# A change to a kernel

A Trainium2 kernel in raw Bass. Each change is traced through the code before it is run; then its result is given, and at the end why.

## The inputs

From the reference program:

~~~python
D_MODEL = 1024
BATCH = 1
SEQ = 256
DEPTH = 1
M_HEADS = 4
M_HEAD_DIM = 128
M_WIDTH = M_HEADS * M_HEAD_DIM
M_CONV = 4
M_CHUNK = 64
A_HEADS = 8
A_HEAD_DIM = 64
A_WIDTH = A_HEADS * A_HEAD_DIM
MOBA_BLOCK = 256
MOBA_TOPK = 3
Q_BLOCK = 64
ROPE_THETA = 10000.0
D_FF = ((8 * D_MODEL + 3 * 256 - 1) // (3 * 256)) * 256
N_MOD = 6
IN_SPLITS = (M_WIDTH, M_WIDTH, M_WIDTH, M_WIDTH, M_HEADS, M_HEADS, A_WIDTH, A_WIDTH, A_WIDTH, D_MODEL, D_MODEL)
D_IN = 4 * M_WIDTH + 2 * M_HEADS + 3 * A_WIDTH + 2 * D_MODEL
F_GATE_OFFSET = 4 * M_WIDTH + M_HEADS
RMS_EPS = 1e-6
POOL_WINDOWS = (2, 4, 8, 16)
N_POOL_GROUPS = len(POOL_WINDOWS)
POOL_GROUP_DIM = D_MODEL // 8
POOL_WIDTH = N_POOL_GROUPS * POOL_GROUP_DIM
SSD_WIDTH = D_MODEL
SSD_HEAD_DIM = 64
SSD_HEADS = SSD_WIDTH // SSD_HEAD_DIM
SSD_GROUPS = 2
HEADS_PER_GROUP = SSD_HEADS // SSD_GROUPS
SSD_STATE = 128
SSD_CONV = 4
SSD_CHUNK = 128
CONV_DIM = SSD_WIDTH + 2 * SSD_GROUPS * SSD_STATE
PEER_HEADS = 8
D_KEY = 256
def setup_inputs(seed=0):
    out = dict(first_inputs(seed))
    for name, value in second_inputs(seed + 1).items():
        if name != "x":
            out[name + "_2"] = value
    return out
def setup_inputs(seed=0):
    import zlib
    import numpy as np
    out = dict(_drawn_inputs(seed))
    spreads = {}
    factors = {'ada_b': 2.704,
     'norm1_g': 8.0,
     'norm2_g': 7.099,
     'conv_b': 64.0,
     'm_norm_g': 8.0,
     'norm_mix_2': 6.003,
     'norm_ffn_2': 22.064,
     'pool_b_2': 8.0,
     'pool_scale_2': 3.61,
     'conv_b_2': 21.836,
     'd_skip_2': 200.0,
     'ssd_norm_2': 36.118,
     'norm_final_2': 25.711}
    for name, (base, spread) in spreads.items():
        noise = np.random.default_rng([zlib.crc32(name.encode()), seed]).standard_normal(out[name].shape)
        drawn = base * np.exp(spread * noise) if base else spread * noise
        out[name] = jnp.asarray(drawn.astype(out[name].dtype))
    for name, factor in factors.items():
        out[name] = (out[name] * factor).astype(out[name].dtype)
    return out
~~~

## The kernel

This version passes the check below. Parts that the changes do not touch are left out, as marked.

~~~python
from contextlib import ExitStack, contextmanager
import concourse.bass as bass
from concourse import mybir
F32 = mybir.dt.float32
F32R = mybir.dt.float32r
I32 = mybir.dt.int32
U32 = mybir.dt.uint32
ALU = mybir.AluOpType
ACT = mybir.ActivationFunctionType
AX = mybir.AxisListType
P = 128
T = 256
NT = T // P
D = 1024
KC = D // P
MH, MD = 4, 128
AH, AD = 8, 64
FF = 2816
FC = FF // P
CONV = 4
SH, SP = 16, 64
SG = 2
POOLS = (2, 4, 8, 16)
# ... lines 24 to 30 stand in the diff
LOWEST = -3.0e38
LATE = 64
EARLY = LATE - 16
MAGIC = 12582912.0
TWO_PI = (6.28125, 0.0019350051879882812, 3.0199157663446432e-07)
PI_BELOW = 3.1415925
Z_MO, Z_GA, Z_GB, Z_N = 8, 12, 20, 28
TOK_BLOCKS = 4
COLS = {}
for _name, _width in (
    ("ada_b", 48), ("norm1", 8), ("norm2", 8), ("normf", 8), ("b_feat", Z_N), ("conv_w", 32), ("conv_b", 8),
    ("m_norm", 4), ("ada_b2", 48), ("norm_mix", 8), ("norm_ffn", 8), ("norm_final", 8), ("pool_b", 4),
    ("pool_scale", 4), ("conv_w2", 48), ("conv_b2", 12), ("d_skip", 8), ("ssd_norm", 8), ("b_i", 1), ("b_f", 1),
    ("dt_bias", 1), ("a_log", 1), ("inv_freq", 32),
):
    COLS[_name] = (sum(w for _, w in COLS.values()), _width)
NCOLS = sum(w for _, w in COLS.values())
STREAM = (("tok", 16), ("gates", 1), ("feat", 28), ("proj", 8), ("wout", 8), ("gateup", 44), ("down", 22),
          ("dt", 1), ("win2", 24), ("wout2", 12), ("query", 16), ("expert_down", 128), ("expert_up", 128))
UNITS = sum(n for _, n in STREAM)
# ... lines 51 to 61 stand in the diff
DVE_LAST = 127
MIX_FIRST = 152
GROUP = 4
GATE_BANKS = 3
IOTA_BANK = 3
def starts(stages):
    at, n = {}, 0
# ... lines 69 to 71 left out
    return at
A_AT, D_AT = starts(RING_A), starts(RING_D)
BESIDE_Z = {8: ("qkT", 0), 9: ("qkT", 2), 10: ("qkT", 4), 11: ("qkT", 6), 17: ("probsT", 0), 18: ("probsT", 2),
            19: ("probsT", 4), 20: ("probsT", 6), 21: ("attn", 0), 22: ("attn", 2)}
MIXER_BANKS = {}
for _u in range(2 * MH, Z_N):
    MIXER_BANKS["z", _u] = A_AT["mixers"] + len(MIXER_BANKS)
# ... lines 79 to 88 stand in the diff
        self.loop = None
    def value(self, back=0):
        return self.n - back if self.loop is None else self.loop + (self.n - back)
@contextmanager
def repeat(eng, times, per):
    before = {c: c.n for c in per}
    with eng.Fori(0, times) as i:
# ... lines 96 to 103 left out
        self.eng, self.sem, self.count = eng, sem, Count()
# ... lines 105 to 108 left out
class Fill:
    def __init__(self, pe, psum, ready, drained):
        self.pe, self.psum, self.ready, self.drained, self.count = pe, psum, ready, drained, Count()
    def bank(self):
        n = self.count.n
        self.count.n += 1
        assert n >= BANKS or self.count.loop is None
        if n >= BANKS:
            self.pe.wait_ge(self.drained, self.count.value(BANKS))
        return self.psum[:, n % BANKS, :]
    def full(self, ins):
        ins.then_inc(self.ready, 1)
class Empty:
    def __init__(self, eng, psum, ready, drained):
        self.eng, self.psum, self.ready, self.drained, self.count = eng, psum, ready, drained, Count()
    def bank(self):
        n = self.count.n
        self.count.n += 1
        self.eng.wait_ge(self.ready, self.count.value())
        return self.psum[:, n % BANKS, :]
    def free(self, ins, settle=False):
        ins.then_inc(self.drained, 1)
        if settle:
            self.eng.wait_ge(self.drained, self.count.value())
def two_mixers_program(nc, x, c, c_2, pos, cols_in, bias_tok, pool_w, keys, ada, ada2, gates, tok, feat, proj,
                       wout, gateup, down, dt, win2, wout2, query, expert_down, expert_up, out):
    with ExitStack() as ctx:
        def sb(name, shape, dt=F32):
            return ctx.enter_context(nc.sbuf_tensor(name, shape, dt))
        sems = {}
        def sem(name):
            if name not in sems:
                sems[name] = ctx.enter_context(nc.semaphore(name))
            return sems[name]
        psA = ctx.enter_context(nc.psum_tensor("psA", [P, BANKS, 512], F32))
# ... lines 144 to 187 left out
        ADA_SLOTS = 4
# ... lines 189 to 224 left out
        after = ADA_SLOTS * D + 2 * D
        keysT = part(arena, after, 16, NK)
        z2T = part(arena, after + 2048, 24, T)
        at = after + 2048 + 24 * T
        xbcT = part(arena, at, XBC, T)
        at += XBC * T
        mixT = part(arena, at, MIXC, T)
        at += MIXC * T
        xs_tok = part(arena, at, NT, D)
        at += NT * D
        cbT = part(arena, at, SG, 3 * P)
        at += SG * 3 * P
        ssd_w = part(arena, at, 4, 3 * P)
        at += 4 * 3 * P
        xn2 = part(arena, at, KC, T)
        at += KC * T
        pool_wt = part(arena, at, NPOOL, P)
        at += NPOOL * P
        assert at <= 28672
        PADDED = T + 16
        pool_a = part(arena, at, NPOOL, PADDED)
        at += NPOOL * PADDED
        pool_b = part(arena, at, NPOOL, PADDED)
        at += NPOOL * PADDED
        inv_t = part(arena, at, 2, T)
# ... lines 250 to 253 left out
        mix_hi, mix_lo = split_in("mix", ADA_SLOTS * D + 4096, MIXC)
# ... lines 255 to 280 left out
        rinv = sb("rinv", [P, T])
        rms = sb("rms", [P, T])
# ... lines 283 to 285 left out
        scores = part(arena, 28672, NT, 2 * QH, NK)
# ... lines 287 to 293 left out
        picksT = part(late, 0, 3, T)
# ... lines 295 to 302 left out
        GROUPS = 2
# ... lines 304 to 306 left out
        def col(name, j=0, n=1, parts=P):
            a, w = COLS[name]
            assert j + n <= w
            return cols[0:parts, a + j:a + j + n]
# ... lines 311 to 315 left out
        a_ready, a_drained = sem("a_ready"), sem("a_drained")
        d_ready, d_drained = sem("d_ready"), sem("d_drained")
        block = ctx.enter_context(nc.Block())
        @block.sync
        def _(sp):
# ... lines 321 to 324 left out
            sp.dma_start(c_row[:, 0, :], c.broadcast_to([P, D])).then_inc(sem("c_in"), 16)
            sp.dma_start(bias_rows[0:TOK_BLOCKS, 0:512], bias_tok[:, :]).then_inc(sem("bias_in"), 16)
            units, adas = Count(), Count()
            def load(src, width=1024):
                n = units.n
                units.n += 1
                if n >= SLOTS:
                    v = 2 * (n - SLOTS) + 2
                    sp.wait_ge(lo_ready, v if units.loop is None else units.loop * 2 + v)
                dst = raw[:, n % SLOTS * 1024:(n % SLOTS + 1) * 1024]
                if width < 1024:
                    dst = dst.rearrange("p (a n) -> p a n", n=width)
                sp.dma_start(dst, src).then_inc(raw_full[n % SLOTS], 16)
# ... lines 338 to 343 left out
            def stream(src, n, beside=None):
                turns, rest = divmod(n, 4)
                with repeat(sp, turns, {units: 4, adas: 4} if beside else {units: 4}) as i:
                    for j in range(4):
                        load(src(i * 4 + j))
                        if beside:
                            load_ada(beside(i * 4 + j))
                for j in range(turns * 4, n):
                    load(src(j))
# ... lines 353 to 365 left out
            for u in range(Z_N):
# ... lines 367 to 369 left out
                if u == 12:
                    sp.dma_start(c_row[:, 1, :], c_2.broadcast_to([P, D])).then_inc(sem("c_in"), 16)
# ... lines 372 to 379 left out
            for u in range(4):
                load(gateup[u])
            for i in range(5):
                for j in range(8):
                    load(gateup[i * 8 + (j + 4)])
                    if j % 2 == 1:
                        load_ada(ada2[i * 4 + j // 2])
                    if j % 4 == 3:
                        load_ada(ada2[i * 2 + (j // 4 + 20)])
            stream(lambda u: down[u], 8, lambda u: ada[u + 40])
            stream(lambda u: down[u + 8], 8, lambda u: ada2[u + 30])
            for j in range(6):
                load(down[16 + j])
# ... lines 393 to 402 stand in the diff
                if u % 2 == 1:
                    load_ada(ada2[u // 2 + 40])
            stream(lambda u: expert_down[u], 128)
            stream(lambda u: expert_up[:, u, :], 128)
            for k in range(KC // 2):
                sp.wait_ge(sem("y_ready"), 2 * k + 2)
                sp.dma_start(out[:, 2 * k:2 * k + 2, :], mT[:, 2 * k:2 * k + 2, :]).then_inc(sem("out_stored"), 16)
            sp.wait_ge(sem("out_stored"), 16 * (KC // 2))
        @block.gpsimd
        def _(pool):
# ... lines 413 to 433 left out
            def sum_heads():
                for k in range(1, KC // 2):
                    pool.wait_ge(sem("y_squares"), k + 1)
                    own(nc.gpsimd.tensor_tensor(xn2[:, 0:2, :], xn2[:, 0:2, :], xn2[:, 2 * k:2 * k + 2, :], ALU.add))
                nc.gpsimd.tensor_tensor(xn2[:, 0, :], xn2[:, 0, :], xn2[:, 1, :], ALU.add).then_inc(sem("y_sums"), 1)
# ... lines 439 to 449 left out
        def _(act):
            A = Empty(act, psA, a_ready, a_drained)
            own = Own(act, sem("act_own"))
            def silu_c(k):
                act.wait_ge(sem("c_in"), 16 * (k + 1))
                nc.scalar.activation(c_row[:, k, :], c_row[:, k, :], ACT.Silu).then_inc(sem("c_act"), 1)
            act.wait_ge(sem("bias_in"), 16)
            rows = slice(0, TOK_BLOCKS)
            nc.scalar.copy(bias_hi[rows, :], bias_rows[rows, 0:512]).then_inc(sem("bias_hi"), 1)
            halves = Count()
            def next_stage():
                next_stage.n += 1
            next_stage.n = 0
            def split_half():
                n = halves.n
                halves.n += 1
                if n >= SLOTS:
                    act.wait_ge(half_used, halves.value(SLOTS) + next_stage.n)
# ... lines 468 to 472 left out
            def split(n_units=1):
                for _ in range(2 * n_units):
                    split_half()
            def table_of_roots():
                nc.scalar.activation(one_root, eps[:, 0:1], ACT.Sqrt)
            def square(src, sq, j, n, ready, signal):
                act.wait_ge(*ready)
                nc.scalar.activation(sq[:, j:j + n, :], src[:, j:j + n, :], ACT.Square,
                                     scale=D ** -0.5).then_inc(sem(signal), 1)
            def squares(src, sq, ready, signal="sq_ready"):
                for k in range(KC // 2):
                    square(src, sq, 2 * k, 2, ready(k), signal)
            def roots_of(name):
                if name == "ssq_both":
                    A.count.n += 1
                    act.wait_ge(a_ready, A_AT[name] + 1)
# ... lines 489 to 518 left out
            act.wait_ge(d_ready, D_AT["ssq1"] + 1)
            nc.scalar.activation(rms[:, :], psD[:, D_AT["ssq1"] % BANKS, 0:T], ACT.Sqrt,
                                 bias=eps[:, 0:1]).then_inc(d_drained, 1)
            act.wait_ge(sem("angles"), 1)
            nc.scalar.activation(trig[:, 0:2, :, :], trig[:, 0:2, :, :], ACT.Sin).then_inc(sem("trig"), 1)
            def first_h(j):
# ... lines 525 to 532 left out
                nc.scalar.copy(h_hi[:, j, :], xn[:, j, :]).then_inc(sem("h_hi"), 1)
# ... lines 534 to 555 left out
            def qk_bias(j):
# ... lines 557 to 560 left out
                nc.scalar.activation(b[:, T:2 * T], b[:, 0:T], ACT.Identity,
                                     bias=col("b_feat", j)).then_inc(sem("qk_biased"), 1)
# ... lines 563 to 570 left out
            def m_silu(first):
                for j in range(first, first + 4):
                    act.wait_ge(d_drained, D_AT["qk"] + j + 1)
                    nc.scalar.activation(convT[:, j, :], convT[:, j, :], ACT.Silu,
                                         bias=col("conv_b", j)).then_inc(sem("m_qk"), 1)
            def softmax_exp(first):
                act.wait_ge(sem("nmx"), first // 4 + 1)
# ... lines 578 to 589 left out
            def z_sigmoid(a, b):
                act.wait_ge(a_drained, MIXER_BANKS["z", b - 1] + 1)
# ... lines 592 to 596 left out
            def upper_ym():
                for j in range(MH):
                    act.wait_ge(d_drained, D_AT["ymT"] + j + 1)
                    nc.scalar.copy(y_hi[:, j, :], ymT[:, j, :]).then_inc(sem("y_hi"), 1)
# ... lines 601 to 607 left out
            for u in range(8, Z_N):
# ... lines 609 to 611 left out
                if u in BESIDE_Z:
                    step, first = BESIDE_Z[u]
# ... lines 614 to 628 left out
            def upper_m(j):
                act.wait_ge(sem("merged"), j + 1)
                nc.scalar.copy(h_hi[:, j, :], mT[:, j, :]).then_inc(sem("m_hi"), 1)
# ... lines 632 to 638 left out
            for j in range(KC):
                if j < KC - 1:
                    split(1)
                square(xT[:, :, :], xn, j, 1, (d_drained, D_AT["wout"] + j + 1), "x_squared")
            split(1)
            norm_modulated("ssq2", xn, mods[:, 0, 3 * KC:4 * KC])
            def f_upper(j):
                act.wait_ge(d_drained, j + (D_AT["up"] + 1))
                nc.scalar.copy(f_hi[:, j, :], fT[:, j, :]).then_inc(sem("f_hi"), 1)
# ... lines 648 to 659 left out
            for at, n, src in ((0, T, mask_st[:, :]), (T, P, mask_st[:, 0:P])):
                nc.scalar.copy(mask_r[:, at:at + n], src).then_inc(sem("decay_consts"), 1)
            nc.scalar.copy(ident_r, ident[:, :]).then_inc(sem("decay_consts"), 1)
# ... lines 663 to 670 left out
            squares(xT[:, :, :], xn2, lambda k: (d_drained, D_AT["down"] + k + 1))
# ... lines 672 to 676 left out
            nc.scalar.activation(a_col[0:SH, 0:1], col("a_log", parts=SH), ACT.Exp).then_inc(sem("a_exp"), 1)
            log1p_exp(1)
            def xbc_silu(j):
                act.wait_ge(d_drained, D_AT["xbc"] + j + 1)
                nc.scalar.activation(xbcT[:, j, :], xbcT[:, j, :], ACT.Silu,
                                     bias=col("conv_b2", j)).then_inc(sem("xbc"), 1)
            split(8)
            for j in range(2):
                xbc_silu(j)
            act.wait_ge(sem("dt_rows"), 1)
            for at, n in ((0, 0), (T, P)):
                nc.scalar.copy(u_rows[0:SH, at:at + T - n], r_u[0:SH, n:T]).then_inc(sem("u_upper"), 1)
            for j in range(2, XBC - 2, 2):
# ... lines 690 to 725 stand in the diff
                act.wait_ge(sem("ssd_normed"), j - NPOOL + 1)
                upper_mix(j)
                if j in (5, 7, 9):
                    split(1)
            split(6)
            squares(xT[:, :, :], xn2, lambda k: (d_drained, D_AT["wout2"] + k + 1))
            split(1)
            norm_modulated("ssq_ffn", xn2, mods[:, 1, 3 * KC:4 * KC])
            next_stage()
            for j in range(2 * QH):
                split(1)
                b = A.bank()
                if j >= 4:
                    act.wait_ge(d_ready, D_AT["scores"] + j - 4 + 1)
                A.free(nc.scalar.copy(xn2[:, j % 4, :], b[:, 0:T]))
            act.wait_ge(d_drained, D_AT["scores"] + 2 * QH)
# ... lines 742 to 758 left out
            for j in range(P - LATE + EARLY, P, 2):
                nc.scalar.copy(arena[:, j * T:(j + 2) * T],
                               ones[:, :].unsqueeze(1).broadcast_to([P, 4, P])).then_inc(sem("last_ones"), 1)
# ... lines 762 to 768 left out
            def u_upper(j, slot):
                nc.scalar.copy(u_hi[:, slot, :], U[:, j, :]).then_inc(sem("u_hi"), 1)
# ... lines 771 to 775 left out
            act.wait_ge(a_drained, A_AT["experts"] + P)
# ... lines 777 to 783 left out
            for h in range(2):
                act.wait_ge(sem("y_banks"), 2 * h + 1)
                nc.scalar.copy(y_tok[:, 0, h * HALF:(h + 1) * HALF], psA[:, 2 * h, :]).then_inc(sem("y_first"), 1)
            squares(xT[:, :, :], U[:, 0:KC, :], lambda k: (sem("x_final"), k + 1))
            roots_of("ssq_final")
        @block.vector
        def _(dve):
            Dr = Empty(dve, psD, d_ready, d_drained)
# ... lines 792 to 799 left out
            def ada_block(which, j, c=None):
# ... lines 801 to 805 left out
                V.scalar_tensor_tensor(out=ada_ring[:, s, :], in0=ada_ring[:, s, :], scalar=1.0,
                                       in1=c_row[:, which, :] if c is None else c, op0=ALU.mult, op1=ALU.mult,
                                       accum_out=mods[:, which, bass.ds(j, 1)]).then_inc(ada_used, 1)
# ... lines 809 to 817 left out
            def ada_bias(which, lo, hi, bias, blocks):
                dve.wait_ge(ada_used, blocks)
                own(V.tensor_tensor(mods[:, which, lo * KC:hi * KC], mods[:, which, lo * KC:hi * KC],
                                    col(bias, lo * KC, (hi - lo) * KC), ALU.add))
            def gains(which, k, vec, name):
                own(V.scalar_tensor_tensor(out=scale_cols[:, k, :], in0=mods[:, which, vec * KC:(vec + 1) * KC],
                                           scalar=1.0, in1=col(name, 0, KC), op0=ALU.add, op1=ALU.mult))
            def diagonal(dst, root_cols, inverse_cols, signal):
                own(V.reciprocal(inverse_cols, root_cols))
                for t in range(NT):
                    V.tensor_scalar(dst[:, t, :], ident[:, :], inverse_cols[:, t:t + 1], None,
# ... lines 829 to 837 stand in the diff
                return psA[:, A_AT[name] % BANKS, T:2 * T]
            def scaled(dst, src, gain, inverse, signal):
                for j in range(KC):
                    V.scalar_tensor_tensor(out=dst[:, j, :], in0=src[:, j, :], scalar=gain[:, j:j + 1],
                                           in1=inverse, op0=ALU.mult, op1=ALU.mult).then_inc(sem(signal), 1)
            def norm_modulated(name, xn_, gain, shift):
                inverse = inverse_root(name)
                for j in range(KC + 1):
                    if j < KC:
                        V.scalar_tensor_tensor(out=xn_[:, j, :], in0=xT[:, j, :], scalar=gain[:, j:j + 1],
                                               in1=inverse, op0=ALU.mult,
# ... lines 849 to 855 left out
                if name == "ssq_both":
                    dve.sem_inc(a_drained, 1)
            norm_modulated.n = 0
            def lower(dst, src, upper, signal):
                V.tensor_tensor(dst, src, upper.bitcast(F32), ALU.subtract).then_inc(sem(signal), 1)
# ... lines 861 to 891 left out
            def inverted(j):
                V.tensor_tensor(xn[:, j, :], xT[:, j, :], rinv[:, :], ALU.mult).then_inc(sem("x_inverted"), 1)
# ... lines 894 to 897 left out
            for j in range(KC):
                ada_block(0, j, c_banks)
                if j == 0:
                    dve.wait_ge(d_drained, D_AT["ssq1"] + 1)
# ... lines 902 to 926 left out
            dve.wait_ge(a_ready, A_AT["gates"] + 1)
# ... lines 928 to 930 left out
            dve.sem_inc(a_drained, 1)
# ... lines 932 to 945 left out
            def conv_pair(j, dst, weights, at, biased=None):
                w = COLS[weights][0]
                banks = []
                for k in range(2):
                    b = Dr.bank()
                    if biased is not None:
                        dve.wait_ge(biased, j + k + 1)
                    banks.append(b[:, at:at + T])
                for back in range(CONV):
                    for k in range(2):
                        tap = cols[:, w + (j + k) * CONV + CONV - 1 - back:w + (j + k) * CONV + CONV - back]
                        if back == 0:
                            ins = V.tensor_scalar(dst[:, j + k, :], banks[k], tap, None, ALU.mult)
                        else:
                            dve.wait_ge(own.sem, own.count.value(1 if back < CONV - 1 else 1 - k))
                            ins = V.scalar_tensor_tensor(out=dst[:, j + k, back:T], in0=banks[k][:, 0:T - back],
                                                         scalar=tap, in1=dst[:, j + k, back:T],
                                                         op0=ALU.mult, op1=ALU.add)
                        if back < CONV - 1:
                            ins.then_inc(own.sem, 1)
                            own.count.n += 1
                        else:
                            Dr.free(ins)
            def conv_qk(j):
                conv_pair(j, convT, "conv_w", T, sem("qk_biased"))
            log1p_exp(0, MH, lambda: conv_qk(0))
            conv_qk(2)
            R = slice(0, MH)
# ... lines 974 to 978 left out
            V.tensor_tensor(r_t[R, :], r_abs[R, :], r_u[R, :], ALU.add).then_inc(sem("m_rows"), 1)
            V.tensor_scalar(r_f[R, :], r_u[R, :], -1.0, None, ALU.mult).then_inc(sem("neg_m"), 1)
# ... lines 981 to 1046 left out
            for j in range(MH):
                dve.wait_ge(a_drained, MIXER_BANKS["attn", j] + 1)
# ... lines 1049 to 1054 left out
            dve.wait_ge(d_drained, D_AT["ymT"] + MH)
# ... lines 1056 to 1108 left out
            def up_chunk(j, behind=True):
                b = Dr.bank()
                dve.wait_ge(a_drained, j + (A_AT["gate"] + 1))
# ... lines 1112 to 1136 left out
            norm_modulated("ssq_both", xn2, scale_cols[:, 0, :], mods[:, 1, 0:KC])
# ... lines 1138 to 1141 left out
            Dr.free(V.tensor_scalar(r_f[S, :], Dr.bank()[S, 0:T], col("dt_bias", parts=SH), None, ALU.add),
                    settle=True)
            log1p_exp(1, SH, lambda: conv_pair(0, xbcT, "conv_w2", 0))
            own(V.scalar_tensor_tensor(out=r_i[S, :], in0=r_f[S, :], scalar=0.0, in1=r_l[S, :],
                                       op0=ALU.max, op1=ALU.add))
            conv_pair(2, xbcT, "conv_w2", 0)
            dve.wait_ge(sem("a_exp"), 1)
# ... lines 1149 to 1166 stand in the diff
            for j in range(4):
                t, side = divmod(j, 2)
                heads = slice(side * SH // 2, (side + 1) * SH // 2)
                Dr.free(V.tensor_tensor(
# ... lines 1171 to 1193 stand in the diff
                own(V.tensor_tensor(b[:, g:NPOOL, 16:PADDED], a[:, g:NPOOL, 16:PADDED],
                                    a[:, g:NPOOL, 16 - w:PADDED - w], ALU.add))
            def pool_means():
                wins = [bufs[(g + 1) % 2][:, g, 16:PADDED] for g in range(NPOOL)]
                for g, win in enumerate(wins):
# ... lines 1199 to 1223 stand in the diff
                    y = mixT[:, NPOOL + j, :]
                    V.scalar_tensor_tensor(out=y, in0=y, scalar=col("ssd_norm", j), in1=inverse, op0=ALU.mult,
                                           op1=ALU.mult).then_inc(sem("ssd_normed"), 1)
                if j >= 1:
                    lower_mix(NPOOL + j - 1)
            dve.wait_ge(a_ready, A_AT["x_scale"] + 1)
            scaled(xT, xT, col("normf", 0, KC), psA[:, A_AT["x_scale"] % BANKS, 0:T], "x_normed")
            dve.wait_ge(sem("x_normed"), KC)
            dve.sem_inc(a_drained, 2)
            residual_all(mods[:, 1, 2 * KC:3 * KC])
            norm_modulated("ssq_ffn", xn2, scale_cols[:, 1, :], mods[:, 1, 3 * KC:4 * KC])
            for j in range(2 * QH):
                Dr.free(V.tensor_copy(scores[:, :, j, :], Dr.bank()[:, 0:NT * NK].rearrange("p (t n) -> p t n", t=NT)),
                        settle=j == 2 * QH - 1)
# ... lines 1238 to 1241 left out
            def step(fn):
# ... lines 1243 to 1291 left out
            def one_hots(t):
# ... lines 1293 to 1296 left out
                first, second = hot[:, n % GROUPS, 0, :, :], hot[:, n % GROUPS, 1, :, :]
# ... lines 1298 to 1311 left out
            def multiply_late(j):
# ... lines 1313 to 1316 left out
                V.tensor_tensor(U[:, j, :], b[:, T:2 * T], U[:, j, :], ALU.mult).then_inc(a_drained, 1)
                dve.wait_ge(a_drained, late_n.value() + (A_AT["experts"] + P - LATE))
            one_hots(0)
            dve.wait_ge(a_drained, A_AT["experts"] + P - LATE)
# ... lines 1321 to 1350 left out
            for h in range(2):
                dve.wait_ge(sem("y_banks"), 2 * h + 2)
                V.tensor_copy(y_tok[:, 1, h * HALF:(h + 1) * HALF], psA[:, 2 * h + 1, :]).then_inc(sem("y_second"), 1)
# ... lines 1354 to 1360 left out
        def _(pe):
            A = Fill(pe, psA, a_ready, a_drained)
            Dr = Fill(pe, psD, d_ready, d_drained)
            mm = nc.tensor.matmul
# ... lines 1365 to 1375 left out
            def stage_ends():
                pe.drain().then_inc(half_used, 1)
            def product(o, w, m, start, stop, opens=False):
                first = mm(o, w[0], m[0], start=start, stop=False, skip_group_check=True)
# ... lines 1380 to 1396 left out
            def ssq_both(src, weights):
# ... lines 1398 to 1407 left out
            def half_blocks(b, w, rhs, first, last, ready=None):
                for k in range(4):
                    if ready is not None:
                        pe.wait_ge(*ready(first + k))
# ... lines 1412 to 1415 left out
            def unit(R, rhs, ready=None, beside=None):
                b = R.bank()
                for h in range(2):
                    done = half_blocks(b, half(), rhs, 4 * h, h == 1, ready)
                    if h == 1:
                        R.full(done)
                    if beside:
                        beside(h)
            def columns(R, n, rhs, second=None, ends=True, ready=None):
                per = 4 if second is None else 8
                turns, rest = divmod(n, per)
                def body(count, ready=None):
                    for j in range(count):
                        unit(R if second is None or j % 2 == 0 else second, rhs, ready if j == 0 else None)
                if R.count.n < BANKS or ready:
                    turns -= 1
                    body(per, ready)
                counts = {halves: 2 * per, R.count: 4}
                if second is not None:
                    counts[second.count] = 4
                if turns:
                    with repeat(pe, turns, counts):
                        body(per)
# ... lines 1439 to 1445 stand in the diff
                        n = 4 * h + k
                        done = product(banks[n // 2][:, (n % 2) * T:(n % 2 + 1) * T],
                                       [part_[:, k * P:(k + 1) * P] for part_ in w], rhs,
# ... lines 1449 to 1468 stand in the diff
            h_parts = (h_hi, h_lo)
            def tok_bank(R, block):
                b = R.bank()
                rows = slice(0, TOK_BLOCKS)
                for part_ in (bias_hi, bias_lo):
                    mm(b, block_r[rows, block:block + 1].broadcast_to([TOK_BLOCKS, P]), part_[rows, :],
                       start=part_ is bias_hi, stop=False, skip_group_check=True)
# ... lines 1476 to 1478 left out
            banks = [[tok_bank(A, 2) for _ in range(NT)]]
            banks = [[tok_bank(Dr, 0) for _ in range(NT)], [tok_bank(Dr, 1)]] + banks
# ... lines 1481 to 1509 left out
            def turn_qk(j):
                pe.wait_ge(d_drained, D_AT["tok_qk"] + 2 * NT)
# ... lines 1512 to 1517 left out
            def attn_scores(h):
                pe.wait_ge(a_drained, MIXER_BANKS["qkT", 2 * (h // 2) + 1] + 1)
# ... lines 1520 to 1540 left out
            def attn_out(pr):
                b = A.bank()
                for z in range(2):
                    h = 2 * pr + z
                    pe.wait_ge(a_drained, MIXER_BANKS["probsT", h] + 1)
# ... lines 1546 to 1551 left out
            def m_out(h):
                pe.wait_ge(d_drained, D_AT["m_scores"] + h + 1)
                pe.wait_ge(a_drained, A_AT["tok_v"] + 2 * NT)
# ... lines 1555 to 1568 left out
            for u in range(8, Z_N):
# ... lines 1570 to 1572 left out
                if u in BESIDE_Z:
                    step, first = BESIDE_Z[u]
                    for j in range(2):
                        in_ring_a[step](first + j)
                if u in in_ring_d:
                    step, first = in_ring_d[u]
# ... lines 1579 to 1581 left out
            with repeat(pe, 2, {halves: 8, Dr.count: 8}):
                for _ in range(8):
                    b = Dr.bank()
                    y = [part_[:, _ % 2 * 4:_ % 2 * 4 + 4, :] for part_ in (y_hi, y_lo)]
                    ready = (lambda k: (sem("y_lo"), 4 + k + 1)) if _ == 0 else None
                    Dr.full(half_blocks(b, half(), y, 0, True, ready))
            stage_ends()
            columns(Dr, 8, h_parts, ready=lambda k: (sem("m_lo"), k + 1))
# ... lines 1590 to 1594 left out
            columns(A, 44, h_parts, Dr, ready=lambda k: (sem("h_lo"), KC + k + 1))
            row_blocks(FC, (f_hi, f_lo), lambda k: (sem("f_lo"), k + 1))
            pe.wait_ge(sem("both_w"), 1)
            ssq_both(xn2, both_w)
            unit(Dr, h_parts, lambda k: (sem("h_lo"), 2 * KC + k + 1))
            stage_ends()
            columns(Dr, XBC, h_parts, ends=False)
            def dt_cols():
# ... lines 1603 to 1610 left out
            def turn_xs(j):
                t, side = divmod(j, 2)
                pe.wait_ge(sem("xbc"), 4 * side + 4)
                b = Dr.bank()
                for k in range(4):
                    last = nc.tensor.transpose(b[:, k * P:(k + 1) * P], xbcT[:, side * 4 + k, t * P:(t + 1) * P],
                                               ident[:, :])
                Dr.full(last)
            def cb(g):
                pe.wait_ge(sem("xbc"), XBC)
                bs_, cs_ = xbcT[:, KC + g, :], xbcT[:, KC + SG + g, :]
# ... lines 1622 to 1634 stand in the diff
                mm(b[:, 0:3 * P], picks_r[rows, h:h + 1].broadcast_to([LOW_ROWS + SH, P]), u_rows[rows, :],
                   start=True, stop=False, skip_group_check=True)
                A.full(mm(b[:, 0:3 * P], ident_r, mask_r, start=False, stop=True, skip_group_check=True))
            def ssd_pair(j):
                pe.wait_ge(sem("ssd_w"), j + 1)
                b = Dr.bank()
                for z in range(2):
                    h = 2 * j + z
                    o = b[z * SP:(z + 1) * SP, :]
                    w = ssd_w[:, h % 4, :]
                    mm(o[:, 0:T], xs_tok[:, 0, h * SP:(h + 1) * SP], w[:, 0:T], start=True, stop=False,
                       skip_group_check=True)
                    last = mm(o[:, P:T], xs_tok[:, 1, h * SP:(h + 1) * SP], w[:, T:3 * P], start=False, stop=True,
                              skip_group_check=True)
# ... lines 1649 to 1672 stand in the diff
                A.full(mm(b[:, 0:T], ones[:, :], xn2[:, 0, :], start=True, stop=True))
            row_blocks(MIXC, (mix_hi, mix_lo), lambda k: (sem("mix_lo"), k + 1), ssq_heads)
            ssq(xn2)
            pe.wait_ge(sem("keys_in"), 16)
            def key_scores(j):
                pe.wait_ge(a_drained, A_AT["query"] + j + 1)
                b = Dr.bank()
                for t in range(NT):
                    last = mm(b[:, t * NK:(t + 1) * NK], xn2[:, j % 4, t * P:(t + 1) * P], keysT[:, j, :],
                              start=True, stop=True)
                Dr.full(last)
            for j in range(2 * QH):
                unit(A, h_parts, (lambda k: (sem("h_lo"), 3 * KC + k + 1)) if j == 0 else None)
# ... lines 1686 to 1719 left out
            pe.wait_ge(a_drained, A_AT["experts"] + P)
# ... lines 1721 to 1746 left out
def kernel(**inputs):
# ... lines 1748 to 1770 left out
    win2 = np.concatenate([w_in2[:, 1536:3072], w_in2[:, 512:1536], w_in2[:, 0:512]], axis=1)
# ... lines 1772 to 1823 left out
~~~

## The check

Each version is built for the chip and then run in the instruction-level simulator with its race detector on. The run must end, and the outputs must be finite and agree with the reference within bounds. A version can fail by a data race, a semaphore race, a deadlock, NaN or inf, wrong values, a read of memory that it has not written, or a refusal by the build. The simulator fills memory that was never written with NaN and refuses most reads of bytes that still belong to an earlier tile. The race detector takes semaphore waits and drains, with what follows from them, as order. Queue order serves between TensorE's matmuls and transposes, except in the row-tile case below; on another engine it does not order a compute instruction's write after an earlier compute instruction's read, whatever the distance. It also counts as data races, when nothing orders them, two engines on one PSUM bank and 32-partition quadrant, reads included; two matmuls from different row tiles of one tiling mode into one bank and quadrant; and two Pool instructions in which different Q7 cores both read or both write the same 16 partitions, the cores being counted from each operand's start partition. A wait on an engine's compute instruction covers its earlier compute instructions. Most reads of SBUF or PSUM bytes last written under another tensor's name are refused, padding included.

## Change 1, to the kernel above

~~~diff
--- before.py
+++ after.py
@@ -24,7 +24,7 @@
 NPOOL = len(POOLS)
 XBC = 12
 MIXC = NPOOL + KC
-Z2_Z, Z2_POOL = XBC, XBC + KC
+Z2_POOL, Z2_Z = XBC, XBC + NPOOL
 QH, NK, TOPK = 8, 128, 16
 EPS = 1e-6
 FAR = -1e30
@@ -51,11 +51,11 @@
 SLOTS = 4
 HALF = 512
 RING_A = (("tok_v", 4), ("gates", 1), ("mixers", 40), ("ssq2", 1), ("gate", 22),
-          ("ssq_both", 1), ("win2_z", 8), ("ssd_decay", 20), ("x_scale", 1), ("ssq_ssd", 1), ("ssq_ffn", 1), ("query", 16),
+          ("ssq_both", 1), ("win2_pool", 4), ("win2_z", 8), ("ssd_decay", 16), ("x_scale", 1), ("ssq_ssd", 1), ("ssq_ffn", 1), ("query", 16),
           ("experts", 128), ("ssq_final", 1))
 RING_D = (("ssq1", 1), ("tok_qk", 4), ("qk", 8), ("gate_cols", 1), ("attn_scores", 8), ("m_decay", 4), ("m_scores", 4),
           ("m_out", 4), ("ymT", 4), ("proj", 16), ("wout", 8), ("up", 22), ("down", 4), ("dt", 1), ("xbc", 12), ("dt_cols", 1),
-          ("xs_tok", 4), ("cb", 2), ("ssd", 8), ("pool", 4), ("wout2", 4), ("scores", 16), ("picksT", 3))
+          ("xs_tok", 4), ("pool", 4), ("cb", 2), ("ssd", 8), ("wout2", 4), ("scores", 16), ("picksT", 3))
 BANKS = 4
 DVE_LOWERS = 128
 DVE_FIRST = 61
@@ -79,10 +79,6 @@
     if _u in BESIDE_Z:
         for _k in range(2):
             MIXER_BANKS[BESIDE_Z[_u][0], BESIDE_Z[_u][1] + _k] = A_AT["mixers"] + len(MIXER_BANKS)
-def decay_bank(h):
-    return A_AT["ssd_decay"] + h + min(h // 2 + 1, NPOOL)
-def pool_bank(g):
-    return A_AT["ssd_decay"] + 3 * g
 class Count:
     def __init__(self):
         self.n = 0
@@ -393,10 +389,13 @@
                 if j < 2:
                     load_ada(ada2[38 + j])
             load(dt[0])
-            stream(lambda u: win2[u], 24)
+            stream(lambda u: win2[u], XBC)
+            for j in range(NPOOL):
+                load(win2[XBC + KC + j])
             sp.wait_ge(d_drained, D_AT["down"] + 4)
             sp.dma_start(pool_wt, pool_w[:, :, :]).then_inc(sem("pool_w_in"), 16)
             sp.dma_start(keysT, keys[:, :, :]).then_inc(sem("keys_in"), 16)
+            stream(lambda u: win2[u + XBC], KC)
             stream(lambda u: wout2[u], 12)
             for u in range(16):
                 load(query[u])
@@ -690,36 +689,34 @@
                 split(1)
                 for k in range(2):
                     xbc_silu(j + k)
-            for j in range(KC):
-                if j < KC - 1:
-                    split(1)
-                A.free(nc.scalar.activation(z2T[:, Z2_Z + j, :], A.bank()[:, 0:T], ACT.Silu))
+            def upper_mix(j):
+                nc.scalar.copy(mix_hi[:, j, :], mixT[:, j, :]).then_inc(sem("mix_hi"), 1)
+            for j in range(NPOOL):
+                split(1)
+                A.free(nc.scalar.copy(z2T[:, Z2_POOL + j, :], A.bank()[:, 0:T]))
                 if j in (2, 3):
                     xbc_silu(XBC - 4 + j)
-            split(1)
+            for j in range(KC):
+                split(1)
+                A.free(nc.scalar.activation(z2T[:, Z2_Z + j, :], A.bank()[:, 0:T], ACT.Silu))
+                if j >= KC - NPOOL:
+                    act.wait_ge(d_drained, D_AT["pool"] + j - (KC - NPOOL) + 1)
+                    upper_mix(j - (KC - NPOOL))
             act.wait_ge(d_drained, D_AT["dt_cols"] + 1)
             for h in range(SH):
-                if h % 2 == 0 and h // 2 < NPOOL:
-                    A.free(nc.scalar.copy(z2T[:, Z2_POOL + h // 2, :], A.bank()[:, 0:T]))
                 if h >= 4:
                     act.wait_ge(d_ready, D_AT["ssd"] + (h - 4) // 2 + 1)
                 b = A.bank()
                 nc.scalar.activation(ssd_w[:, h % 4, 0:T], b[:, 0:T], ACT.Exp, bias=s_cols[:, 0, 0, h:h + 1])
                 A.free(nc.scalar.activation(ssd_w[:, h % 4, T:3 * P], b[:, T:3 * P], ACT.Exp,
                                             bias=s_cols[:, 0, 1, h:h + 1]))
-                if h % 2 == 1 and h // 2 < NPOOL:
-                    split(1)
-            def upper_mix(j):
-                nc.scalar.copy(mix_hi[:, j, :], mixT[:, j, :]).then_inc(sem("mix_hi"), 1)
-            def upper_pool():
-                for j in range(NPOOL):
-                    act.wait_ge(d_drained, D_AT["pool"] + j + 1)
-                    upper_mix(j)
+            next_stage()
             table_of_roots()
-            squares(mixT[:, NPOOL:MIXC, :], xn2, lambda k: (sem("ssd_y"), 2 * k + 2), "y_squares")
-            upper_pool()
+            squares(mixT[:, NPOOL:MIXC, :], xn2, lambda k: (d_drained, D_AT["ssd"] + 2 * k + 2), "y_squares")
+            split(1)
             A.count.n += 1
             nc.scalar.activation(rms[:, :], A.bank()[:, 0:T], ACT.Sqrt, bias=eps[:, 0:1]).then_inc(sem("y_roots"), 1)
+            split(1)
             next_stage()
             split(2)
             for j in range(NPOOL, MIXC):
@@ -829,9 +826,10 @@
                                     ALU.mult).then_inc(sem(signal), 1)
             def inverse_root(name):
                 if name != "ssq_both":
+                    inverse = rinv[:, :] if name != "ssq_ssd" else psA[:, A_AT[name] % BANKS, T:2 * T]
                     dve.wait_ge(*((sem("y_roots"), 1) if name == "ssq_ssd" else (a_drained, A_AT[name] + 1)))
-                    own(V.reciprocal(rinv[:, :], rms[:, :]))
-                    return rinv[:, :]
+                    own(V.reciprocal(inverse, rms[:, :]))
+                    return inverse
                 dve.wait_ge(sem("roots"), 1)
                 diagonal(inv_diag, roots[:, 1, :], inverses[:, 1, :], "inv_diag")
                 dve.wait_ge(sem("inv_rows"), 1)
@@ -1149,18 +1147,19 @@
             own(V.tensor_scalar(r_t[S, :], r_i[S, :], a_col[S, 0:1], -1.0, ALU.mult, ALU.mult))
             V.tensor_tensor_scan(r_u[S, :], r_t[S, :], r_s[S, :], 0.0, ALU.add, ALU.add).then_inc(sem("dt_rows"), 1)
             conv_pair(4, xbcT, "conv_w2", 0)
+            own(V.memset(inv_t[:, 0, :], 1.0))
+            own(V.tensor_tensor_scan(inv_t[:, 1, :], inv_t[:, 0, :], inv_t[:, 0, :], 0.0, ALU.add, ALU.max))
+            own(V.memset(pool_a[:, :, 0:16], 0.0))
+            own(V.memset(pool_b[:, :, 0:16], 0.0))
+            own(V.reciprocal(inv_t[:, 0, :], inv_t[:, 1, :]))
+            conv_pair(6, xbcT, "conv_w2", 0)
             dve.wait_ge(sem("u_upper"), 2)
             low = slice(LOW_ROWS, LOW_ROWS + SH)
             for at, n in ((0, 0), (T, P)):
                 V.tensor_tensor(u_rows[low, at:at + T - n], r_u[S, n:T],
                                 u_rows[S, at:at + T - n].bitcast(F32), ALU.subtract).then_inc(sem("u_lower"), 1)
-            for j in range(6, XBC, 2):
+            for j in range(8, XBC, 2):
                 conv_pair(j, xbcT, "conv_w2", 0)
-            own(V.memset(inv_t[:, 0, :], 1.0))
-            own(V.tensor_tensor_scan(inv_t[:, 1, :], inv_t[:, 0, :], inv_t[:, 0, :], 0.0, ALU.add, ALU.max))
-            own(V.memset(pool_a[:, :, 0:16], 0.0))
-            own(V.memset(pool_b[:, :, 0:16], 0.0))
-            own(V.reciprocal(inv_t[:, 0, :], inv_t[:, 1, :]))
             b = Dr.bank()
             V.tensor_scalar(s_cols[:, 0, :, :].rearrange("p t h -> p (t h)"), b[:, 0:2 * SH], -1.0, None, ALU.mult)
             Dr.free(V.tensor_copy(s_cols[:, 1, :, :].rearrange("p t h -> p (t h)"), b[:, 2 * SH:4 * SH]), settle=True)
@@ -1171,23 +1170,10 @@
                     xs_tok[:, t, side * 512:(side + 1) * 512].rearrange("p (h d) -> p h d", d=SP),
                     Dr.bank().rearrange("p (h d) -> p h d", d=SP),
                     s_cols[:, 1, t, heads].unsqueeze(2).broadcast_to([P, SH // 2, SP]), ALU.mult))
-            for g in range(SG):
-                Dr.free(V.tensor_copy(cbT[:, g, :], Dr.bank()[:, 0:3 * P]), settle=True)
-            def ssd_weights(j):
-                g = j // (KC // SG)
-                dve.wait_ge(a_drained, decay_bank(2 * j + 1) + 1)
-                w = ssd_w[:, j % 2 * 2:j % 2 * 2 + 2, :]
-                V.tensor_tensor(w, w, cbT[:, g, :].unsqueeze(1).broadcast_to([P, 2, 3 * P]),
-                                ALU.mult).then_inc(sem("ssd_w"), 1)
-            def ssd_out(j):
-                Dr.free(V.scalar_tensor_tensor(out=mixT[:, NPOOL + j, :], in0=xbcT[:, j, :], scalar=col("d_skip", j),
-                                               in1=Dr.bank()[:, 0:T], op0=ALU.mult, op1=ALU.add), settle=True)
-                V.tensor_tensor(mixT[:, NPOOL + j, :], mixT[:, NPOOL + j, :], z2T[:, Z2_Z + j, :],
-                                ALU.mult).then_inc(sem("ssd_y"), 1)
             bufs = [pool_a, pool_b]
             def pool_sums(g):
                 if g == 0:
-                    dve.wait_ge(a_drained, pool_bank(NPOOL - 1) + 1)
+                    dve.wait_ge(a_drained, A_AT["win2_pool"] + NPOOL)
                     own(V.tensor_copy(pool_a[:, :, 16:PADDED], z2T[:, Z2_POOL:Z2_POOL + NPOOL, :]))
                 w = POOLS[g] // 2
                 a, b = bufs[g % 2], bufs[(g + 1) % 2]
@@ -1199,25 +1185,37 @@
                     own(V.scalar_tensor_tensor(out=win, in0=inv_t[:, 0, :], scalar=1.0 / POOLS[g], in1=win,
                                                op0=ALU.max, op1=ALU.mult))
                     V.tensor_tensor(win, win, z2T[:, Z2_POOL + g, :], ALU.subtract).then_inc(sem("pooled"), 1)
+            def lower_mix(j):
+                dve.wait_ge(sem("mix_hi"), j + 1)
+                lower(mix_lo[:, j, :], mixT[:, j, :], mix_hi[:, j, :], "mix_lo")
+            for g in range(NPOOL):
+                pool_sums(g)
+            pool_means()
+            for g in range(NPOOL):
+                Dr.free(V.tensor_scalar(mixT[:, g, :], Dr.bank()[:, 0:T], col("pool_b", g), col("pool_scale", g),
+                                        ALU.add, ALU.mult))
+                if g >= 1:
+                    lower_mix(g - 1)
+            lower_mix(NPOOL - 1)
+            for g in range(SG):
+                Dr.free(V.tensor_copy(cbT[:, g, :], Dr.bank()[:, 0:3 * P]), settle=True)
+            def ssd_weights(j):
+                g = j // (KC // SG)
+                dve.wait_ge(a_drained, A_AT["ssd_decay"] + 2 * j + 2)
+                w = ssd_w[:, j % 2 * 2:j % 2 * 2 + 2, :]
+                V.tensor_tensor(w, w, cbT[:, g, :].unsqueeze(1).broadcast_to([P, 2, 3 * P]),
+                                ALU.mult).then_inc(sem("ssd_w"), 1)
+            def ssd_out(j):
+                b = Dr.bank()[:, 0:T]
+                own(V.scalar_tensor_tensor(out=b, in0=xbcT[:, j, :], scalar=col("d_skip", j), in1=b,
+                                           op0=ALU.mult, op1=ALU.add))
+                Dr.free(V.tensor_tensor(mixT[:, NPOOL + j, :], b, z2T[:, Z2_Z + j, :], ALU.mult))
             dve.wait_ge(sem("xbc"), XBC)
             for j in range(KC):
                 ssd_weights(j)
                 if j >= 1:
                     ssd_out(j - 1)
-                if 4 <= j < 6:
-                    pool_sums(2 * j - 8)
-                    pool_sums(2 * j - 7)
-                if j == 6:
-                    pool_means()
             ssd_out(KC - 1)
-            for g in range(NPOOL):
-                Dr.free(V.tensor_scalar(mixT[:, g, :], Dr.bank()[:, 0:T], col("pool_b", g), col("pool_scale", g),
-                                        ALU.add, ALU.mult))
-            def lower_mix(j):
-                dve.wait_ge(sem("mix_hi"), j + 1)
-                lower(mix_lo[:, j, :], mixT[:, j, :], mix_hi[:, j, :], "mix_lo")
-            for j in range(NPOOL):
-                lower_mix(j)
             inverse = inverse_root("ssq_ssd")
             for j in range(KC + 1):
                 if j < KC:
@@ -1439,7 +1437,7 @@
                 body(rest)
                 if ends:
                     stage_ends()
-            def row_unit(banks, rhs, first, last, R):
+            def row_unit(banks, rhs, first, last, R, between=None):
                 for h in range(2):
                     w = half()
                     for k in range(4):
@@ -1449,20 +1447,21 @@
                                        start=first and n % 2 == 0, stop=last, opens=k == 0)
                         if last and n % 2 == 1:
                             R.full(done)
-            def row_blocks(n, rhs, ready, behind_first=None):
+                    if between and h == 0:
+                        between()
+            def row_blocks(n, rhs, ready, in_second=None):
                 banks = [Dr.bank() for _ in range(BANKS)]
-                def one(k, first=False, last=False):
+                def one(k, first=False, last=False, between=None):
                     pe.wait_ge(*ready(k))
-                    row_unit(banks, [part_[:, k, :] for part_ in rhs], first, last, Dr)
+                    row_unit(banks, [part_[:, k, :] for part_ in rhs], first, last, Dr, between)
                 one(0, first=True)
-                if behind_first:
-                    behind_first()
-                turns, rest = divmod(n - 2, 4)
+                one(1, between=in_second)
+                turns, rest = divmod(n - 3, 4)
                 with repeat(pe, turns, {halves: 8}) as i:
                     for j in range(4):
-                        one(i * 4 + (j + 1))
+                        one(i * 4 + (j + 2))
                 for j in range(rest):
-                    one(turns * 4 + 1 + j)
+                    one(turns * 4 + 2 + j)
                 one(n - 1, last=True)
                 stage_ends()
             pe.wait_ge(sem("consts"), 1)
@@ -1622,13 +1621,20 @@
                 b = Dr.bank()
                 mm(b[:, 0:T], bs_[:, 0:P], cs_, start=True, stop=True)
                 Dr.full(mm(b[:, T:3 * P], bs_[:, P:T], cs_[:, P:T], start=True, stop=True))
-            behind_z = {1: (dt_cols,), 2: (turn_xs, 0), 3: (turn_xs, 1), 4: (turn_xs, 2), 5: (turn_xs, 3),
-                        6: (cb, 0), 7: (cb, 1)}
-            for j in range(KC):
+            def pooled(g):
+                pe.wait_ge(sem("pool_w_in"), 16)
+                pe.wait_ge(sem("pooled"), g + 1)
+                b = Dr.bank()
+                Dr.full(mm(b[:, 0:T], pool_wt[:, g, :], (pool_b, pool_a)[g % 2][:, g, 16:PADDED],
+                           start=True, stop=True))
+            behind = {0: (dt_cols,), 1: (turn_xs, 0), 2: (turn_xs, 1), 3: (turn_xs, 2), 4: (turn_xs, 3),
+                      7: (pooled, 0), 8: (pooled, 1), 9: (pooled, 2), 10: (pooled, 3)}
+            for j in range(NPOOL + KC):
                 unit(A, h_parts)
-                if j in behind_z:
-                    step, *which = behind_z[j]
+                if j in behind:
+                    step, *which = behind[j]
                     step(*which)
+            stage_ends()
             def ssd_decay(h):
                 b = A.bank()
                 rows = slice(0, LOW_ROWS + SH)
@@ -1649,24 +1655,17 @@
                 Dr.full(last)
             pe.wait_ge(sem("decay_consts"), 7)
             pe.wait_ge(sem("u_lower"), 2)
-            for j in range(KC + 1):
-                if j < NPOOL:
-                    unit(A, h_parts)
-                    if j == NPOOL - 1:
-                        stage_ends()
-                if j < KC:
-                    ssd_decay(2 * j)
-                    ssd_decay(2 * j + 1)
-                if j == KC - 1:
+            for h in range(2):
+                ssd_decay(h)
+            for g in range(SG):
+                cb(g)
+            for j in range(KC):
+                if j < KC - 1:
+                    ssd_decay(2 * j + 2)
+                    ssd_decay(2 * j + 3)
+                else:
                     A.full(inverse_rows(A.bank(), x_diag, "x_diag", 0))
-                if j >= 1:
-                    ssd_pair(j - 1)
-            pe.wait_ge(sem("pool_w_in"), 16)
-            for g in range(NPOOL):
-                pe.wait_ge(sem("pooled"), g + 1)
-                b = Dr.bank()
-                Dr.full(mm(b[:, 0:T], pool_wt[:, g, :], (pool_b, pool_a)[g % 2][:, g, 16:PADDED],
-                           start=True, stop=True))
+                ssd_pair(j)
             def ssq_heads():
                 b = A.bank()
                 pe.wait_ge(sem("y_sums"), 1)
~~~

### Trace

1. Hunks in order.
- Constants: `Z2_POOL, Z2_Z = XBC, XBC + NPOOL`, so pool rows of z2T are 12..15 and z rows 16..23. RING_A gets `win2_pool` 4, `win2_z` 8, `ssd_decay` 16. RING_D moves `pool` before `cb`.
- `decay_bank` and `pool_bank` go.
- sync: win2 loads run 0..11, 20..23, then 12..19.
- scalar: pool copies first, z activations second, pool `upper_mix` inside the z loop; splits and `next_stage()` calls rearranged; y squares wait on d_drained.
- vector: ssq_ssd inverse goes into a psA bank; pool work moves ahead of cb; `ssd_out` works in place in its psD bank; `ssd_y` is gone.
- tensor: `between` in `row_unit`, `in_second` in `row_blocks`, a new `behind` table, one `stage_ends()` after 12 units, decay reordered.

2. Does the load order match the consumption? win2 is xbc (12 units), z (8), pool (4). `load(win2[XBC + KC + j])` gives 20..23, then `win2[u + XBC]` gives 12..19. The tensor engine runs 12 columns, then `for j in range(NPOOL + KC)`, and scalar drains four pool copies and then eight z activations. Total 24, as STREAM says.

3. Overlay: z2T starts at word 6144 + 2048 = 8192 and spans 24·256 words, up to 14336. `split_in("mix", ADA_SLOTS * D + 4096, MIXC)` also starts at 8192. Its body is left out; with 3072 words per half, mix_lo[j] would be z2T row 12+j. Does `lower_mix(0)` overwrite pool row 12 too soon? It waits for mix_hi 1, which follows `act.wait_ge(d_drained, D_AT["pool"] + ...)`, which follows the bank filled by `pooled(0)`, which waits for `pooled` 1, the increment of the subtraction that reads row 12. Vector queue order is not needed, because the chain of waits orders read and write. Rows 16..23 are overwritten only after `ssd_normed`, behind the drains of ssd.

4. Ring D order. Tensor: dt_cols behind unit 0, xs_tok behind 1..4, pool behind 7..10, cb 0 and 1 after decays 0 and 1, then ssd. Vector: dt_cols, xs, pool, cb, ssd. These agree. At z j=4 (unit 8) scalar waits for pool drain 1; `pooled(0)` stands behind unit 7 and needs the four pool drains and nothing that scalar issues later, so it resolves. At z j=7 the wait is for pool drain 4, filled behind unit 10, which precedes unit 11. No cycle.

5. Decay: decays 0 and 1, then at j=0 decays 2 and 3 and ssd_pair(0). Decay 4 at j=1 needs bank decay 0 drained. Scalar at h=4 waits for d_ready ssd+1, filled at j=0. At j=7 `inverse_rows` takes the x_scale bank and ssd_pair(7) follows. `ssd_weights(j)` waits for ssd_decay + 2j+2. All satisfiable.

6. New operands. `ssd_out` has one PSUM tensor input per instruction and fp32 output, which meets the PSUM limit on vector inputs in the Trainium skill's PSUM page; `own` separates the two instructions. The ssq_ssd inverse is written at columns T:2T after `y_roots`, when scalar has finished reading the bank, and that bank is released only by `dve.sem_inc(a_drained, 2)`. Clean.

7. `row_blocks` counts: one(0), one(1), divmod(9, 4) = 2 turns of 4, rest 1, one(11): 1+1+8+1+1 = 12. For the down stage, n=22: divmod(19, 4) = 4 turns, rest 3: 2+16+3+1 = 22. Right.

8. Splits on scalar. Each `split(1)` turns one raw unit into two halves; `if n >= SLOTS: act.wait_ge(half_used, ...)` with SLOTS = 4 lets four halves, two units, be outstanding. Do the totals stay the same?
Before the change, from `split(8)`: 8 + 4 (j = 2, 4, 6, 8) = 12; the z loop 7, then 1; decay 4 (h = 1, 3, 5, 7): 24. Then split(2), 3 at j = 5, 7, 9, and split(6): 35 before `squares(... D_AT["wout2"] ...)`; one more after it, 36; then 16 in the query loop, 52.
Units consumed from xbc on: 12 + 12 + 12 = 36 through wout2. That squares call waits for wout2 banks, which need all 36 units, so the passing code must enter `split(8)` at least one unit ahead. Its lead there comes from left-out, unchanged lines. With lead 1, the split after squares is query unit 0.
After the change: 12, then 4 in the pool loop, 8 in the z loop: 24. Then `split(1)` after squares of y, `split(1)` after the Sqrt: 26. The retained lines `next_stage()`, `split(2)`, three, and `split(6)` still follow: 37. So two units more than before, and nothing later is taken away.

9. Stage marks: scalar now calls `next_stage()` both after the decay loop and at the retained place, so twice. The tensor engine still drains once for win2 (`stage_ends()` after the 12 units) and once in `row_blocks`. The expected half_used is thus also raised by one beyond before.

10. Is the surplus harmful at once? With lead 1, the z loop ends having split wout2 0. The two new splits are wout2 1 and 2, needing halves of the last z unit and of wout2 0 to be used; the tensor engine can run wout2 0..3, since mix_lo 1..4 exist, so these pass, and ssq_heads behind the first half of unit 1 gets its weights. split(2): wout2 3, 4. The three at j = 5, 7, 9: units 5, 6, 7. split(6): 8, 9, 10, 11, query 0, query 1. Then, after squares, `split(1)` is query 2.

11. Query 2 needs the slots of query 0, four halves earlier. So the wait requires tensor to have used query 0. Tensor's first query unit waits for `sem("h_lo"), 3 * KC + k + 1`. Those come from the vector `norm_modulated("ssq_ffn", ...)`, whose inverse_root waits for `a_drained, A_AT["ssq_ffn"] + 1`, the drain that scalar's own `norm_modulated("ssq_ffn", ...)` must give, and that stands after the split in question. Scalar waits for tensor, tensor for vector, vector for scalar. A larger lead only moves the block earlier. The raised half_used target may already stop query 1's second half, inside split(6), before the squares; its exact base lies in left-out lines, but either place closes the same cycle.

12. Could the split body (lines left out) skip the wait? The printed `act.wait_ge(half_used, halves.value(SLOTS) + next_stage.n)` is unconditional past four halves. No path escapes. Even if it did, two splits would outlast the loaded units.

13. Weighing: loads, overlay, banks and operands hold. The surplus of two splits and one stage mark gives a circular wait around the query stage on every schedule. No earlier race was found. The forecast is a hang.

Verdict before the run: it deadlocks (chance of passing: 4 in 100).

### Result

The version deadlocked.

~~~text
DeadlockException: Deadlock detected!
simulate(): machine quiescent with 18 timeline(s) still parked — deadlock:
  core 0 I-1094: parked on SemWait { wait: SyncWait { sync_type: semaphore, id: 108, ant_name: Some("hi_ready"), wait_mode: sem_ge_reg, wait_value: None, wait_reg: Some("Pool_tmp_1091") }, receive_overhead_ns: 35 }
  core 0 I-11271: parked on SemWait { wait: SyncWait { sync_type: semaphore, id: 109, ant_name: Some("lo_ready"), wait_mode: sem_ge_reg, wait_value: None, wait_reg: Some("SP_tmp_751") }, receive_overhead_ns: 0 }
  core 0 I-2339: parked on SemWait { wait: SyncWait { sync_type: semaphore, id: 110, ant_name: Some("half_used"), wait_mode: sem_ge_imm, wait_value: Some(319), wait_reg: None }, receive_overhead_ns: 4 }
  core 0 I-4480: parked on SemWait { wait: SyncWait { sync_type: semaphore, id: 170, ant_name: Some("mix_hi"), wait_mode: sem_ge_imm, wait_value: Some(5), wait_reg: None }, receive_overhead_ns: 7 }
[cut]
~~~

## Trying a fix

Steps 8 and 9 found it: the retained `next_stage()` and `split(2)` repeat what the change added. Likely inside `split(2)`, scalar waits for `half_used` 319; `upper_mix(4)` follows, so vector waits for `mix_hi` 5 and tensor lacks `mix_lo` 5. The early mark and two single splits stay.

~~~diff
--- before.py
+++ after.py
@@ -718,6 +718,4 @@
             nc.scalar.activation(rms[:, :], A.bank()[:, 0:T], ACT.Sqrt, bias=eps[:, 0:1]).then_inc(sem("y_roots"), 1)
             split(1)
-            next_stage()
-            split(2)
             for j in range(NPOOL, MIXC):
                 act.wait_ge(sem("ssd_normed"), j - NPOOL + 1)
~~~

Splits from `split(8)` to the wout2 squares return to 35, 24 + 2 + 3 + 6, and one mark again stands for the one win2 `stage_ends()`. The splits before `upper_mix(4)` then ask only for halves that `mix_lo` 1 to 4 let tensor open. The early mark fits if scalar leads by two units there, which rests on left-out lines. A race or overlay in the moved pool work could still show, but the printed waits cover it. Chance of passing: 77 in 100.

The patched version passed the check.

The run confirms that the duplicated mark and units were the whole fault that the check could see; the patched version was not run on a chip. The patch cures the fault and adds no order. It keeps the early mark, both single splits beside the y work and every overlap, and no other printed place needs mending. The two-unit lead was a guess at left-out lines, and neither deleted line was tested alone.

## Why change 1 failed

A split-ahead wait must have a target that the consumer can reach without anything that the waiter issues later. The rule comes from `halves.value(SLOTS) + next_stage.n` and the message. Before the change the old mark and `split(2)` were the only ones between the decay loop and `upper_mix(NPOOL)`, so the count stayed reachable. The Trainium skill's "Debugging Trainium Hangs" names unsatisfiable semaphore waits as a cause, so a chip would hang too (not run).

The trace in hindsight. The forecast of a hang was right; the stall is earlier than claimed. Steps 8 and 9 hold: 37 units against 35, and one extra mark. Step 10 fails with its lead of 1. The lead is likely 2, so its "split(2): wout2 3, 4" are 4 and 5. On one reading, for the second half of unit 5, global index 2 * 157 + 1 = 315, the target is 316 - 4 + 7 = 319: six printed tensor stage ends and the duplicate. The earlier scalar marks stand in left-out lines; with one more of them, the first half of unit 5 gives 315 - 4 + 8 = 319 too. Either half lies inside `split(2)` if the lead is 2. With `mix_lo` at 4, tensor reaches 318, one less than the target. Step 11's places, query 1 and query 2, were never reached: the loop met runs through `mix_hi` and `mix_lo`, not `h_lo` and ssq_ffn. Step 13's "around the query stage" falls with it.

To carry over. When split-ahead calls and a stage mark are moved in a producer that waits on a shared use count, recount both up to each wait, using the real lead, and compare the target with what the consumer can reach before it needs the producer's next output.
